# A change to a kernel

A Trainium2 kernel in raw Bass. Each change is traced through the code before it is run; then its result is given, and at the end why.

## The inputs

From the reference program:

~~~python
D_MODEL = 2048
BATCH = 1
SEQ = 256
DEPTH = 1
GRID_W = 64
CTX_LEN = 256
D_MIX = D_MODEL
GDN_HEADS = 8
GDN_DK = 128
GDN_DV = 128
GDN_W = GDN_HEADS * GDN_DV
FOURIER_W = D_MIX - GDN_W
FOURIER_GROUPS = 8
FOURIER_GC = FOURIER_W // FOURIER_GROUPS
CONV_K = 5
CHUNK = 64
D_FF = 5632
N_MOD = 9
RMS_EPS = 1e-6
L2_EPS = 1e-6
DT_MIN = 1e-3
DT_MAX = 1e-1
P_IN = 4 * GDN_W + 4 * GDN_HEADS + FOURIER_W
kernel_name = 'hybrid_gdn_fnet_macaron_prefix'
_drawn_inputs = setup_inputs
def setup_inputs(seed: int = 0) -> dict:
    key = jax.random.key(seed)
    ks = jax.random.split(key, 24)
    f32 = jnp.float32
    nrm = lambda kk, shape, fan: jax.random.normal(kk, shape, f32) * (fan ** -0.5)
    gain = lambda kk, shape: 1.0 + 0.02 * jax.random.normal(kk, shape, f32)
    dt = jnp.exp(jax.random.uniform(ks[14], (DEPTH, 2, GDN_HEADS), f32, math.log(DT_MIN), math.log(DT_MAX)))
    return {
        'x': jax.random.normal(ks[0], (BATCH, SEQ, D_MODEL), f32),
        'c': jax.random.normal(ks[1], (BATCH, D_MODEL), f32),
        'ctx': jax.random.normal(ks[2], (BATCH, CTX_LEN, D_MODEL), f32),
        'c_ctx': jax.random.normal(ks[3], (D_MODEL,), f32),
        'w_mod': 0.5 * nrm(ks[4], (DEPTH, D_MODEL, N_MOD * D_MODEL), D_MODEL),
        'b_mod': 0.02 * jax.random.normal(ks[5], (DEPTH, N_MOD * D_MODEL), f32),
        'g_pre': gain(ks[6], (DEPTH, 3, D_MODEL)),
        'g_post': gain(ks[7], (DEPTH, 3, D_MODEL)),
        'w1_gate': nrm(ks[8], (DEPTH, D_MODEL, D_FF), D_MODEL),
        'w1_up': nrm(ks[9], (DEPTH, D_MODEL, D_FF), D_MODEL),
        'w1_down': nrm(ks[10], (DEPTH, D_FF, D_MODEL), D_FF),
        'w_in': nrm(ks[11], (DEPTH, D_MODEL, P_IN), D_MODEL),
        'conv_w': nrm(ks[12], (DEPTH, CONV_K, 3 * GDN_W), CONV_K),
        'a_log': jnp.log(jax.random.uniform(ks[13], (DEPTH, 2, GDN_HEADS), f32, 1.0, 16.0)),
        'dt_bias': dt + jnp.log(-jnp.expm1(-dt)),
        'g_onorm': gain(ks[15], (DEPTH, GDN_DV)),
        'w_out': nrm(ks[16], (DEPTH, D_MIX, D_MODEL), D_MIX),
        'w2_gate': nrm(ks[17], (DEPTH, D_MODEL, D_FF), D_MODEL),
        'w2_up': nrm(ks[18], (DEPTH, D_MODEL, D_FF), D_MODEL),
        'w2_down': nrm(ks[19], (DEPTH, D_FF, D_MODEL), D_FF),
    }
def setup_inputs(seed=0):
    import zlib
    import numpy as np
    out = dict(_drawn_inputs(seed))
    spreads = {}
    factors = {'c_ctx': 3.379, 'g_pre': 5.954, 'g_post': 7.649, 'g_onorm': 8.0}
    for name, (base, spread) in spreads.items():
        noise = np.random.default_rng([zlib.crc32(name.encode()), seed]).standard_normal(out[name].shape)
        drawn = base * np.exp(spread * noise) if base else spread * noise
        out[name] = __import__('jax').numpy.asarray(drawn.astype(out[name].dtype))
    for name, factor in factors.items():
        out[name] = (out[name] * factor).astype(out[name].dtype)
    return out
~~~

## The kernel

This version passes the check below. Parts that the changes do not touch are left out, as marked.

~~~python
from contextlib import ExitStack
import numpy as np
import concourse.bass as bass
from concourse import mybir
F32 = mybir.dt.float32
F32R = mybir.dt.float32r
ALU = mybir.AluOpType
ACT = mybir.ActivationFunctionType
ds = bass.ds
P = 128
D = 2048
KT = D // P
CTX = 256
SEQ = 256
TOK = CTX + SEQ
DFF = 5632
HEADS = 8
# ... lines 18 to 21 left out
CHUNK = 64
STEPS = TOK // CHUNK
LSTEPS = SEQ // CHUNK
# ... lines 25 to 55 left out
S_F = Segment(S_Z, 2, PAT_IN)
S_OUT = Segment(S_F, 4, PAT_IN)
S_F2 = Segment(S_OUT, ROUNDS - 1, PAT_B)
# ... lines 59 to 65 stand in the diff
def conv_total(n):
    return 16 * min(n + 1, KV_PAIRS) + 8 * max(0, n + 1 - KV_PAIRS)
def pair_bank(n):
# ... lines 69 to 74 left out
def shape_constants():
# ... lines 76 to 93 left out
    c2 = np.concatenate([x.astype(np.float64) for x in masks] + [np.cos(pc), np.sin(pc), cos_t, sin_t], 1)
    return c1, c2.astype(np.float32)
def build_layer(nc, x, c, ctx, c_ctx, w_mod, b_mod, g_pre, g_post, w1_gate, w1_up, w1_down, w_in, conv_w,
                a_log, dt_bias, g_onorm, w_out, w2_gate, w2_up, w2_down, const1, const2, out):
    with ExitStack() as es:
# ... lines 99 to 107 left out
        def sb(name, shape, offset, dt=F32):
            size = int(np.prod(shape[1:])) * 4
            assert offset % 32 == 0 and offset + size <= R_END, name
            return nc.alloc_sbuf_tensor_at(name, shape, dt, offset=offset)
# ... lines 112 to 160 left out
        R_LATE = cb.at
# ... lines 162 to 170 left out
        c2 = ra("c2", [P, C2_COLS])
        g_T = ra("g_T", [P, 2, STEPS, CHUNK])
        g_S = ra("g_S", [P, 2, STEPS, CHUNK])
        g_Y = ra("g_Y", [P, STEPS, CHUNK])
        rp = Bump(R_PARTS, R_TMP)
        kbg = rp("kbg", [P, STEPS, P])
        vb = rp("vb", [P, STEPS, P])
        n_mat = rp("n_mat", [P, STEPS, CHUNK])
        d_mat = rp("d_mat", [P, STEPS, CHUNK])
        n_T = rp("n_T", [P, 2, STEPS, CHUNK])
# ... lines 181 to 184 left out
        gam_row = rp("gam_row", [P, 2, LSTEPS, CHUNK])
        rx = Bump(R_XN + 32768, R_ACC)
        kd = rx("kd", [P, 2, STEPS, P])
        pT = rx("pT", [P, 2, LSTEPS, P])
        qg = rx("qg", [P, 2, 2, LSTEPS, CHUNK])
        wT = rx("wT", [P, STEPS, P])
        vt = rx("vt", [P, STEPS, P])
# ... lines 192 to 194 left out
        r_o = rx("r_o", [P, SEQ])
        o_out = rx("o_out", [P, SEQ])
        f_mid = rx("f_mid", [P, 2, 2 * P])
# ... lines 198 to 206 stand in the diff
        xn_f = sb("xn_f", [P, KT, TOK], R_XN)
# ... lines 208 to 214 stand in the diff
        def flat(ap):
            return ap.rearrange("p a b -> p (a b)")
        def grp(ap, g):
# ... lines 218 to 220 left out
        def every(m):
            return m.unsqueeze(1).to_broadcast([P, STEPS, m.shape[1]])
# ... lines 223 to 232 left out
        B_Y, B_XT, B_X, B_A, B_B, B_S0, B_S1, B_O = range(8)
        ps = es.enter_context(nc.psum_tensor("ps", [P, 8, 512], F32))
        def sem(name):
            return es.enter_context(nc.semaphore(name))
        vec_in, c1_in, x_re, c2_in, out_sem = sem("vec_in"), sem("c1_in"), sem("x_re"), sem("c2_in"), sem("out_sem")
        x_landed = [sem(f"x_landed{n}") for n in range(4)]
        raw_landed = [sem(f"raw_landed{n}") for n in range(RAW_SLOTS)]
        raw_free = [sem(f"raw_free{n}") for n in range(RAW_SLOTS)]
        hi_ready = sem("hi_ready")
        even_ready = sem("even_ready")
        units_done = sem("units_done")
        vecs_T, vecs_ok, c_ok, mod_T, mod_ok, mod_copied = (
            sem("vecs_T"), sem("vecs_ok"), sem("c_ok"), sem("mod_T"), sem("mod_ok"), sem("mod_copied"))
        cpad_zero = sem("cpad_zero")
        ssq_ok, ms_ok, root_ok, rb_ok, x_scaled, xT_ok, xT_used = (
            sem("ssq_ok"), sem("ms_ok"), sem("root_ok"), sem("rb_ok"), sem("x_scaled"), sem("xT_ok"), sem("xT_used"))
        v_ok, v_hi, xn_ok = sem("v_ok"), sem("v_hi"), sem("xn_ok")
        sq_ok, sq_used, gated, x_ok, scaled, consts_ok = (
            sem("sq_ok"), sem("sq_used"), sem("gated"), sem("x_ok"), sem("scaled"), sem("consts_ok"))
        kept = sem("kept")
        silu_ok, h_ok, h_hi, h_split, down_tile, down_added = (
            sem("silu_ok"), sem("h_ok"), sem("h_hi"), sem("h_split"), sem("down_tile"), sem("down_added"))
        in_copied = sem("in_copied")
        def chunk_src(w, rows, r0, n_rows, col, n_cols):
            return w[0].rearrange("(k p) n -> p k n", p=P)[:, ds(r0, n_rows), ds(col, n_cols)]
        mod_half, scaled_ctx = sem("mod_half"), sem("scaled_ctx")
# ... lines 259 to 269 stand in the diff
        }
        hs = {k: sem(k) for k in PER}
# ... lines 272 to 277 stand in the diff
                                      "ab_me", "ab_g", "ab_b", "ab_ea", "abT", "abT_ok", "gcum", "gexp", "ab_bg")}
        class Head:
            def __init__(self, eng, h):
                self.eng, self.h = eng, h
            def wait(self, name, n=None):
                self.eng.wait_ge(hs[name], self.h * PER[name] + (PER[name] if n is None else n))
            def last(self, *names):
                self.ago(1, *names)
            def ago(self, back_by, *names):
                if self.h >= back_by:
                    for name in names:
                        self.eng.wait_ge(hs[name], (self.h - back_by + 1) * PER[name])
# ... lines 290 to 293 left out
        def _(sp):
            def load(seg, i, n, src):
# ... lines 296 to 298 left out
                sp.wait_ge(raw_free[slot], per * i + lap + 1)
                k = src.shape[1] if len(src.shape) == 3 else 1
                dst = raw[:, slot, :].rearrange("p (k n) -> p k n", k=k)
                sp.dma_start(dst, src).then_inc(raw_landed[slot], 16)
# ... lines 303 to 321 left out
            for t in range(4):
                src = (ctx if t < 2 else x)[0, (t % 2) * P:(t % 2 + 1) * P, :]
                sp.dma_start(x_in[:, t, :], src).then_inc(x_landed[t], 16)
# ... lines 325 to 343 left out
            with sp.Fori(0, 2) as i:
                load_pairs(S_Q, i, w_in, 0)
            with sp.Fori(0, 2) as i:
                load_pairs(S_Z, i, w_in, 3072)
            with sp.Fori(0, 2) as i:
                load_pairs(S_F, i, w_in, 4096 + 4 * HEADS)
# ... lines 350 to 356 stand in the diff
            with sp.Fori(0, S_OUT.iters) as i:
                load_pairs(S_OUT, i, w_out, 0)
            with sp.Fori(0, S_F2.iters) as i:
                load_round(S_F2, i, i, None, w2_gate, w2_up, w2_down)
            load_round(S_F2L, 0, ROUNDS - 1, None, w2_gate, w2_up, w2_down)
            for t in range(2):
                sp.wait_ge(out_copied, 4 * (t + 1))
                sp.dma_start(out[0, t * P:(t + 1) * P, :], out_rows[:, t, :]).then_inc(out_sem, 16)
            sp.wait_ge(out_sem, 32)
        @block.gpsimd
        def _(pool):
# ... lines 368 to 375 left out
            for t in range(4):
                src = (ctx if t < 2 else x)[0, (t % 2) * P:(t % 2 + 1) * P, :]
# ... lines 378 to 396 stand in the diff
                nc.scalar.activation(ab_e, ab_e, ACT.Exp, scale=-1.0).then_inc(A["ab_e"], 1)
                nc.scalar.activation(ealog[:], alog[:], ACT.Exp).then_inc(A["ab_ea"], 1)
# ... lines 399 to 401 left out
            if part == 2:
                act.wait_ge(A["ab_m"], 1)
                nc.scalar.activation(ab_ln, ab_ln, ACT.Exp).then_inc(A["ab_me"], 1)
            if part == 3:
                act.wait_ge(A["gcum"], 1)
                nc.scalar.activation(sc_all[:, K_GAMMA:N_SC].rearrange("p k h s -> p (k h s)"),
                                     ps[:, 6, 0:256], ACT.Exp).then_inc(A["gexp"], 1)
        def mixer_act(act, split_first):
            def decays(a):
                a.wait("e_mm")
                a.last("n_half")
                nc.scalar.activation(flat(d_mat[:]), ps[:, B_A, :], ACT.Exp).then_inc(hs["e_exp"], 1)
# ... lines 414 to 431 stand in the diff
                m.last("p_half")
                nc.scalar.activation(flat(dT[:]), ps[:, B_A, 0:SEQ], ACT.Exp).then_inc(hs["dT_exp"], 1)
            def fnet_mid(m):
                m.wait("f_a")
                m.last("f_b")
                nc.scalar.activation(flat(f_mid[:]), ps[:, B_A, :], ACT.Copy).then_inc(hs["f_mid_ok"], 1)
            def fnet_hi(m):
                m.wait("f_v")
                nc.scalar.activation(flat(xn2[:, 0, m.h + HEADS:m.h + HEADS + 1, :]), f_out[:], ACT.Copy)\
                    .then_inc(hs["f_hi"], 1)
            def w_out_of(m):
                m.wait("w_mm")
                m.last("oT_mm")
                for half, rows in enumerate(HALVES):
                    nc.scalar.activation(wT[:, :, rows],
                                         ps[:, B_XT + half, :].rearrange("p (s c) -> p s c", c=CHUNK),
                                         ACT.Copy).then_inc(hs["w_ok"], 1)
            def vt_out_of(m, g):
                m.wait("vt_mm", g + 1)
                m.last("u_ok")
                nc.scalar.activation(flat(grp(vt, g)), ps[:, (B_Y, B_XT)[g], :], ACT.Copy).then_inc(hs["vt_ok"], 1)
# ... lines 453 to 456 left out
            def out_root(b):
                b.wait("oss_mm")
                b.last("o_n1")
                nc.scalar.activation(r_o[:], ps[:, B_O, SEQ:2 * SEQ], ACT.Ln, scale=1.0 / P, bias=eps_b)\
                    .then_inc(hs["oss_ln"], 1)
                b.wait("oss_ln")
                nc.scalar.activation(r_o[:], r_o[:], ACT.Exp, scale=-0.5).then_inc(hs["oss_inv"], 1)
            def out_hi(b):
                b.wait("o_n2")
                nc.scalar.activation(flat(xn2[:, 0, b.h:b.h + 1, :]), o_out[:], ACT.Copy).then_inc(hs["o_hi"], 1)
# ... lines 467 to 496 stand in the diff
                n = len(seg.pattern) if j == len(seg.at) else seg.at[j]
                p = seg.pos + n
# ... lines 499 to 504 left out
                nc.scalar.activation(parts[:, unit % PART_SLOTS, 0, :], raw[:, slot, b * UNIT:(b + 1) * UNIT],
                                     ACT.Copy).then_inc(hi_ready, 1)
            def ffn_round(seg, i, G, N, gpart, row=None, last=False, j0=0):
                ubase = PART_SLOTS + 2 * (seg.weight + j0) + 2 * len(seg.at) * i
                for u in range(24):
                    if u in (8, 16):
                        s = u // 8 - 1
                        act.wait_ge(h_ok, 2 * G + s + 2)
                        nc.scalar.activation(gpart[:, 0, 2 * s:2 * s + 2, :], h_f32[:, :, 0:N],
                                             ACT.Copy).then_inc(h_hi, 1)
# ... lines 515 to 522 left out
                    if row is not None and u == 20:
                        act.wait_ge(mod_mm, row - 1)
                        act.wait_ge(mod_ok, row + 7)
                        nc.scalar.activation(mod_row[:], ps[:, 7, :], ACT.Copy).then_inc(mod_copied, 1)
# ... lines 527 to 646 left out
            def evict(n, N):
# ... lines 648 to 654 left out
                if n >= CONV_PAIRS:
                    t = 2 * (n - KV_PAIRS)
                    nc.scalar.activation(qzf[:, t:t + 2, :], ps[:, bank:bank + 2, 0:N],
                                         ACT.Silu if n < Z_PAIRS else ACT.Copy).then_inc(proj_copied, 1)
# ... lines 659 to 664 left out
            def norm_root(h):
# ... lines 666 to 674 left out
                nc.scalar.activation(r_k, r_k, ACT.Exp, scale=-0.5).then_inc(nr_ok, 1)
                nc.scalar.activation(r_q, r_q, ACT.Exp, scale=-0.5, bias=lnp_b).then_inc(nr_ok, 1)
            act.wait_ge(const_ok, 2)
            for n, (seg, i, pr) in enumerate(PROJ):
# ... lines 679 to 681 left out
                for uu in range(4):
# ... lines 683 to 686 left out
                        gates_act(act, ((8, 1), (8, 3), (9, 2), (11, 1)).index((n, uu)))
                    v = 4 * (n - Z_PAIRS) + uu
# ... lines 689 to 694 stand in the diff
                act.wait_ge(units_done, PART_SLOTS + 2 * seg.weight + 8 * i + 4 * pr + 4)
                evict(n, N)
# ... lines 697 to 699 left out
            norm_root(HEADS - 1)
            def split_first():
                act.wait_ge(hs["p_ok"], HEADS * PER["p_ok"])
                act.wait_ge(hs["qg_ok"], HEADS)
                act.wait_ge(hs["vt_mm"], HEADS * PER["vt_mm"])
                for b in range(2):
                    unit = 2 * S_OUT.weight + b
                    act.wait_ge(raw_landed[S_OUT.pos % RAW_SLOTS], 16 * (S_OUT.pos // RAW_SLOTS + 1))
                    nc.scalar.activation(parts[:, unit % PART_SLOTS, 0, :],
                                         raw[:, S_OUT.pos % RAW_SLOTS, b * UNIT:(b + 1) * UNIT],
                                         ACT.Copy).then_inc(hi_ready, 1)
# ... lines 711 to 725 left out
        def gates_dve(dve, part):
# ... lines 727 to 761 left out
            if part == 6:
                dve.wait_ge(A["gexp"], 1)
# ... lines 764 to 767 left out
        def mixer_dve(dve, split_first):
# ... lines 769 to 776 left out
            def chunk_half(a):
                a.wait("e_exp")
                a.wait("kk_mm")
                a.last("nT_mm")
                nc.vector.tensor_tensor(flat(n_mat[:]), flat(d_mat[:]), ps[:, B_B, :], ALU.mult).then_inc(hs["n_half"], 1)
            def chunk_matrix(a):
                a.wait("sb_ok")
                a.wait("n_half")
# ... lines 785 to 796 stand in the diff
                S = g_S[:, a.h % 2]
                nc.vector.tensor_tensor(S, n_T[:, a.h % 2], every(M1T), ALU.mult).then_inc(hs["s_half"], 1)
                a.wait("s_half")
                nc.vector.tensor_tensor(S, every(PAIR_ID), S, ALU.subtract).then_inc(hs["s_init"], 1)
            def token_k(m, g, part):
                src = ps[:, (B_A, B_B)[g], :].rearrange("p (s c) -> p s c", s=4)
                if part == 0:
                    m.wait("kT", g + 1)
                    m.ago(2, "dh_mm")
                    nc.vector.tensor_tensor(grp(kd[:, m.h % 2], g), src, coef(m, K_KD, g), ALU.mult)\
                        .then_inc(hs["kd_ok"], 1)
                else:
                    m.last("w_mm")
                    nc.vector.tensor_tensor(grp(kbg, g), src, coef(m, K_BG, g), ALU.mult).then_inc(hs["kbg_ok"], 1)
            def level_Y(m, lv):
                m.wait("y_mm", lv + 1)
# ... lines 813 to 825 stand in the diff
                    m.wait("s_ok", lv)
                else:
                    m.wait("s_init")
                S = flat(g_S[:, m.h % 2])
                nc.vector.tensor_tensor(S, S, ps[:, B_X, :], ALU.subtract).then_inc(hs["s_ok"], 1)
            def query_gates(m):
                m.wait("gam_exp")
                m.ago(2, "oT_mm")
                q4 = qzf[:, m.h, :].rearrange("p (c j) -> p c j", j=CHUNK)
                nc.vector.tensor_tensor(qg[:, m.h % 2], gam_row[:],
                                        q4.unsqueeze(1).to_broadcast([P, 2, LSTEPS, CHUNK]), ALU.mult)\
                    .then_inc(hs["qg_ok"], 1)
            def query_half(m):
                m.wait("dT_exp")
                m.wait("qk_mm")
                nc.vector.tensor_tensor(flat(p_h[:]), flat(dT[:]), ps[:, B_B, 0:SEQ], ALU.mult).then_inc(hs["p_half"], 1)
            def query_matrix(m):
                m.wait("p_half")
                m.ago(2, "oT_mm")
                low, high = HALVES
                for rows, t, src in ((low, slice(0, 4), p_h[low]), (high, slice(0, 3), p_h[high, 2::-1, :]),
                                     (high, slice(3, 4), p_h[high, 3:4, :])):
                    nc.vector.tensor_tensor(pT[rows, m.h % 2, t, rows], src,
                                            P_INCL[rows].unsqueeze(1).to_broadcast([CHUNK, src.shape[1], CHUNK]),
                                            ALU.mult).then_inc(hs["p_ok"], 1)
            def fnet_out(m):
                m.wait("f_b")
                m.last("f_hi")
                nc.vector.tensor_copy(f_out[:], ps[:, B_B, 0:SEQ]).then_inc(hs["f_v"], 1)
# ... lines 855 to 859 left out
            def scan_u(b, s):
                b.wait("wh_mm", s)
                nc.vector.tensor_tensor(u_buf[:, s % 2, :], vt[:, s, :], ps[:, B_S0, 256:256 + P], ALU.subtract)\
                    .then_inc(hs["u_ok"], 1)
            def scan_state(b, s):
                b.wait("dh_mm", s + 1)
                if s == 0:
                    nc.vector.tensor_copy(st[:], ps[:, B_S0:B_S1 + 1, 0:P]).then_inc(hs["st_ok"], 1)
                    return
                b.wait("st_ok", 2 * s - 1)
                for d, c_ in enumerate((s, high_block(back(s)))):
                    nc.vector.scalar_tensor_tensor(st[:, d, :], st[:, d, :],
                                                   sc_all[:, K_LASTF + d, b.h, c_:c_ + 1], ps[:, B_S0 + d, 0:P],
                                                   ALU.mult, ALU.add).then_inc(hs["st_ok"], 1)
            def output(b):
                b.wait("oss_inv")
                b.last("o_hi")
                nc.vector.scalar_tensor_tensor(o_out[:], ps[:, B_O, 0:SEQ], onorm[:, 0:1], r_o[:],
                                               ALU.mult, ALU.mult).then_inc(hs["o_n1"], 1)
                b.wait("o_n1")
                nc.vector.tensor_tensor(o_out[:], o_out[:], qzf[:, HEADS + b.h, :], ALU.mult)\
                    .then_inc(hs["o_n2"], 1)
            def output_lo(b):
                b.wait("o_hi")
                nc.vector.tensor_tensor(flat(xn2[:, 1, b.h:b.h + 1, :]), o_out[:],
                                        flat(xn2[:, 0, b.h:b.h + 1, :]).bitcast(F32), ALU.subtract)\
                    .then_inc(hs["o_lo"], 1)
            dve.wait_ge(units_done, PART_SLOTS + 2 * S_OUT.weight)
# ... lines 888 to 905 stand in the diff
                            scan_state(b, s)
                        if s == 2:
                            split_first()
                    output(b)
                    output_lo(b)
# ... lines 911 to 913 left out
                if b:
                    scan_state(b, 0)
# ... lines 916 to 982 stand in the diff
            own_n = [0]
            def link(ins):
# ... lines 985 to 1001 left out
            def mac(seg, i, n, k, both):
# ... lines 1003 to 1008 left out
                for s in range(0 if both else 1, 2):
                    if k == 0:
                        ins = nc.vector.tensor_scalar(macc[:, s, :], raw[:, slot, :], cs[:, k, s:s + 1], None, ALU.mult)
                    else:
                        ins = nc.vector.scalar_tensor_tensor(macc[:, s, :], raw[:, slot, :], cs[:, k, s:s + 1],
# ... lines 1014 to 1081 left out
            def place_mod(row):
                dve.wait_ge(mod_T, row + 7)
                src = ps[:, 5, :].rearrange("p (j c t) -> p t c j", c=4, t=32)
                for s in range(2):
                    ins = nc.vector.tensor_tensor(
# ... lines 1087 to 1178 left out
            def pre(r, N, a, dst):
# ... lines 1180 to 1187 left out
                for k in range(KT):
                    for s in range(s0, 2):
                        c0 = (s - s0) * SEQ
                        ins = nc.vector.scalar_tensor_tensor(a[:, k, c0:c0 + SEQ], a[:, k, c0:c0 + SEQ],
# ... lines 1192 to 1265 left out
        def gates_pe(pe, part):
            A = ab_sem
# ... lines 1268 to 1280 left out
            if part == 1:
                pe.wait_ge(A["abT_ok"], 4)
                pe.wait_ge(masks_in, 16)
# ... lines 1284 to 1287 left out
        def mixer_pe(pe):
            def mm(o, lhsT, rhs, start=True, stop=True):
                return nc.tensor.matmul(o, lhsT, rhs, start=start, stop=stop)
            def inc(ins, name):
                ins.then_inc(hs[name], 1)
            def pair_mm(bank, col, lhsT, rhs, width=CHUNK):
                for rows in HALVES:
                    last = mm(ps[rows, bank, col:col + width], lhsT[rows], rhs[rows])
# ... lines 1296 to 1306 stand in the diff
                inc(last, "kk_mm")
            def token_tiles(bank, tile, g):
                for n in range(3):
                    t0 = 256 * g + CHUNK * n
                    nc.tensor.transpose(ps[:, bank, P * n:P * n + P], kv[:, tile, t0:t0 + P], ident)
                for rows, c_ in zip(HALVES, (4 * g + 3, 4 * g)):
                    last = mm(ps[rows, bank, 3 * P:4 * P], k_chunk(tile, c_), ident)
                return last
            def token_k(m, g, a):
                if g == 0:
                    if a:
                        a.wait("e_exp")
                    m.last("f_mid_ok")
                    m.wait("nT_ok")
                else:
                    if a:
# ... lines 1323 to 1364 stand in the diff
            def fnet_positions(m):
                m.wait("f_mid_ok")
                m.wait("p_half")
                for n, (f, t) in enumerate(((0, 0), (0, 1), (1, 0), (1, 1))):
                    last = mm(ps[:, B_B, 0:SEQ], f_mid[:, t, P * f:P * f + P], dft_t[:, f, t, :], n == 0, n == 3)
                inc(last, "f_b")
            def y_level(m, lv):
                if lv:
                    m.wait("t_ok", lv)
                    m.wait("y_ok", lv)
                else:
                    m.wait("t_init")
                    m.last("vt_ok")
                    m.wait("nT_ok")
# ... lines 1379 to 1397 stand in the diff
            def solve_w(m):
                m.wait("s_ok")
                m.wait("t_ok")
                m.wait("kbg_ok")
                for s in range(STEPS):
                    for half, c_ in enumerate((s, high_block(back(s)))):
# ... lines 1404 to 1407 left out
            def solve_v(m, g):
                m.wait("vb_ok")
                if g:
                    m.wait("w_ok")
# ... lines 1412 to 1417 left out
            def scan_read(b, s):
                b.wait("st_ok", 2 * s - 1)
                mm(ps[0:64, B_S0, 256:256 + P], wT[:, s, 0:64], st[:, 0, :])
                inc(mm(ps[64:128, B_S0, 256:256 + P], wT[:, s, 64:128], st[:, 1, :]), "wh_mm")
                if s >= 4:
                    t = s - 4
                    if t == 0:
                        b.wait("qg_ok")
                        b.last("o_n1")
                    for d, c_ in enumerate((t, LSTEPS - 1 - t)):
                        mm(ps[:, B_O, CHUNK * c_:CHUNK * c_ + CHUNK], st[:, d, :], qg[:, b.h % 2, d, c_, :],
                           t == 0 and d == 0, False)
            def scan_write(b, s):
                if s:
                    b.wait("u_ok", s)
                    u = u_buf[:, s % 2, :]
                else:
                    b.wait("vt_ok")
                    b.wait("w_ok")
                    b.wait("kd_ok")
                    b.last("u_ok", "st_ok")
                    u = vt[:, 0, :]
                if s < STEPS - 1:
                    mm(ps[:, B_S0, 0:P], kd[0:64, b.h % 2, s, :], u[0:64])
                    last = mm(ps[:, B_S1, 0:P], kd[64:128, b.h % 2, high_block(back(s)), :], u[64:128])
                if s >= 4:
                    t = s - 4
                    b.wait("p_ok")
                    o = ps[:, B_O, 0:SEQ].rearrange("p (c j) -> p c j", j=CHUNK)
                    if t < 2:
                        last = mm(o[:, t:4 - t:3 - 2 * t, :], u, pT[:, b.h % 2, t, :], False, False)
                    else:
                        mm(o[:, t, :], u, pT[:, b.h % 2, t, 0:CHUNK], False, False)
                        last = mm(o[:, 3 - t, :], u, pT[:, b.h % 2, t, CHUNK:P], False, t == 3)
                inc(last, "dh_mm" if s < STEPS - 1 else "oT_mm")
            def out_sums(b):
                b.wait("osq")
                inc(mm(ps[:, B_O, SEQ:2 * SEQ], ones, sq_o[:]), "oss_mm")
            pe.wait_ge(norm_ok, 2 * HEADS)
# ... lines 1457 to 1463 stand in the diff
                    decay_sums(a)
                    products_k(a)
                if b:
# ... lines 1467 to 1473 stand in the diff
                            scan_write(b, s)
                        out_sums(b)
                    continue
                y_level(m, 0)
# ... lines 1478 to 1527 stand in the diff
                    scan_write(b, 7)
                fnet_positions(m)
# ... lines 1530 to 1535 left out
        def _(pe):
# ... lines 1537 to 1726 left out
            for n, (seg, i, pr) in enumerate(PROJ):
                N, a = (TOK, xn) if n < KV_PAIRS else (SEQ, lat)
                was = n - 3
# ... lines 1730 to 1743 left out
                            pe.wait_ge(ab_sem["gexp"], 1)
# ... lines 1745 to 1794 left out
~~~

## The check

Each version is built for the chip and then run in the instruction-level simulator with its race detector on. The run must end, and the outputs must be finite and agree with the reference within bounds. A version can fail by a data race, a semaphore race, a deadlock, NaN or inf, wrong values, a read of memory that it has not written, or a refusal by the build. The simulator fills memory that was never written with NaN and refuses most reads of bytes that still belong to an earlier tile.

## Change 1, to the kernel above

~~~diff
--- before.py
+++ after.py
@@ -59,7 +59,8 @@
 S_F2L = Segment(S_F2, 1, PAT_B)
 N_FULL = 4
 N_PAIR = 10
-C2_COLS = N_PAIR * CHUNK + 2 * P + 4 * SEQ
+N_EARLY = 5
+C2_COLS = (N_PAIR - N_EARLY) * CHUNK + 2 * P + 4 * SEQ
 PROJ = ([(S_KV, n // 2, n % 2) for n in range(8)] + [(S_Q, n // 2, n % 2) for n in range(4)]
         + [(S_Z, n // 2, n % 2) for n in range(4)] + [(S_F, n // 2, n % 2) for n in range(4)])
 KV_PAIRS, CONV_PAIRS, Z_PAIRS = 8, 12, 16
@@ -198,9 +199,9 @@
         f_out = rx("f_out", [P, SEQ])
         mask = [masks4[:, n, :] for n in range(N_FULL)]
         INCL = mask[0]
-        pair_mask = [c2[:, n * CHUNK:(n + 1) * CHUNK] for n in range(N_PAIR)]
-        PAIR_ID, P_INCL, P_STRICT, M1, M1T = pair_mask[:5]
-        LEVEL = pair_mask[5:]
+        early = sb("early", [P, N_EARLY, CHUNK], R_LATE + 4 * P)
+        PAIR_ID, P_INCL, P_STRICT, _, M1T = (early[:, n, :] for n in range(N_EARLY))
+        LEVEL = [c2[:, n * CHUNK:(n + 1) * CHUNK] for n in range(N_PAIR - N_EARLY)]
         cv = sb("cv", [P, 4, TOK], R_QZ + 8192)
         gate_buf = sb("gate_buf", [32, 4, TOK], R_QZ)
         ab_x, ab_e, ab_w, ab_ln = (gate_buf[:, n, :] for n in range(4))
@@ -208,7 +209,7 @@
         def spare(n):
             return xn_f[:, 2 * n:2 * n + 2, 0:CTX]
         eps_b, lnp_b = ssq[:, 0:1], ssq[:, 1:2]
-        C_DFT = N_PAIR * CHUNK
+        C_DFT = (N_PAIR - N_EARLY) * CHUNK
         dft_c = c2[:, C_DFT:C_DFT + 2 * P]
         dft_t = c2[:, C_DFT + 2 * P:].rearrange("p (f t n) -> p f t n", f=2, t=2)
         HALVES = (slice(0, CHUNK), slice(CHUNK, P))
@@ -259,11 +260,11 @@
         xt_ok, pick_ok, mac_ctx, mod_mm = sem("xt_ok"), sem("pick_ok"), sem("mac_ctx"), sem("mod_mm")
         PER = {
             "gm_ok": 1, "e_mm": 1, "e_exp": 1, "kk_mm": 1, "sb_ok": 1, "n_half": 1, "n_ok": 1, "nT_mm": 1, "nT_ok": 1,
-            "t_half": 1, "t_init": 1, "s_half": 1, "s_init": 1,
+            "t_init": 1, "s_half": 1, "s_init": 1,
             "kT": 2, "kd_ok": 2, "kbg_ok": 2, "vT": 2, "vb_ok": 8, "gam_mm": 1, "gam_exp": 1, "qg_ok": 1, "dT_mm": 1,
             "dT_exp": 1, "qk_mm": 1, "p_half": 1, "p_ok": 3, "f_a": 1, "f_mid_ok": 1, "f_b": 1, "f_v": 1, "f_hi": 1,
             "f_lo": 1,
-            "y_mm": 5, "y_ok": 5, "xt_mm": 4, "x_mm": 5, "t_ok": 4, "s_ok": 5, "w_mm": 1, "w_ok": 2, "vt_mm": 2,
+            "y_mm": 5, "y_ok": 5, "x_mm": 5, "t_ok": 4, "s_ok": 5, "w_mm": 1, "w_ok": 2, "vt_mm": 2,
             "vt_ok": 2,
             "wh_mm": 7, "u_ok": 7, "dh_mm": 7, "st_ok": 13, "oT_mm": 1, "osq": 1, "oss_mm": 1, "oss_ln": 1,
             "oss_inv": 1, "o_n1": 1, "o_n2": 1, "o_hi": 1, "o_lo": 1,
@@ -272,6 +273,7 @@
         center_ok, conv_op, tile_ok, proj_copied, masks_in, const_ok, pz_ok = (
             sem("center_ok"), sem("conv_op"), sem("tile_ok"), sem("proj_copied"), sem("masks_in"), sem("const_ok"),
             sem("pz_ok"))
+        early_in = sem("early_in")
         nsq_ok, nss_mm, nln_ok, nr_ok, norm_ok = sem("nsq_ok"), sem("nss_mm"), sem("nln_ok"), sem("nr_ok"), sem("norm_ok")
         out_copied, out_T = sem("out_copied"), sem("out_T")
         ab_sem = {k: sem(k) for k in ("ab_x", "ab_abs", "ab_e", "ab_ln", "ab_w", "ab_r0", "ab_rw", "ab_r", "ab_sp", "ab_m",
@@ -350,7 +352,7 @@
             for slot in range(RAW_SLOTS):
                 p = S_OUT.pos + (slot - S_OUT.pos) % RAW_SLOTS
                 sp.wait_ge(raw_free[slot], p // RAW_SLOTS + 1)
-            sp.dma_start(c2[:], const2[:, N_FULL * P:]).then_inc(c2_in, 16)
+            sp.dma_start(c2[:], const2[:, N_FULL * P + N_EARLY * CHUNK:]).then_inc(c2_in, 16)
             sp.wait_ge(hs["vt_mm"], HEADS * PER["vt_mm"])
             sp.wait_ge(hs["s_ok"], HEADS * PER["s_ok"])
             sp.wait_ge(hs["p_ok"], HEADS * PER["p_ok"])
@@ -378,19 +380,23 @@
                 pool.dma_start(x_again[:, t, :], src).then_inc(x_re, 16)
             pool.wait_ge(mod_ok, 16)
             pool.dma_start(masks4[:].rearrange("p n c -> p (n c)"), const2[:, 0:N_FULL * P]).then_inc(masks_in, 16)
+            pool.wait_ge(ab_sem["gexp"], 1)
+            pool.dma_start(early[:].rearrange("p n c -> p (n c)"),
+                           const2[:, N_FULL * P:N_FULL * P + N_EARLY * CHUNK]).then_inc(early_in, 16)
             def strict_beta(a):
                 a.last("n_ok")
                 nc.gpsimd.tensor_tensor(strict_b[:], every(P_STRICT),
                                         sc_all[:, K_BETA, a.h, :].unsqueeze(2).to_broadcast([P, STEPS, CHUNK]),
                                         ALU.mult).then_inc(hs["sb_ok"], 1)
             pool.wait_ge(units_done, PART_SLOTS + 2 * S_OUT.weight)
-            pool.wait_ge(c2_in, 16)
+            pool.wait_ge(early_in, 16)
             pool.wait_ge(ab_sem["abT_ok"], 4)
             for h in range(HEADS):
                 strict_beta(Head(pool, h))
         def gates_act(act, part):
             A = ab_sem
             if part == 0:
+                nc.scalar.preload_act_table_set("natural_log_exp_and_others")
                 act.wait_ge(A["ab_x"], 1)
                 nc.scalar.activation(ab_e, ab_x, ACT.Abs).then_inc(A["ab_abs"], 1)
                 act.wait_ge(A["ab_abs"], 1)
@@ -414,18 +420,18 @@
             def transposed(a):
                 a.wait("nT_mm")
                 a.ago(2, "y_mm", "s_half")
-                nc.scalar.activation(flat(n_T[:, a.h % 2]), ps[:, B_A, :], ACT.Copy).then_inc(hs["nT_ok"], 1)
+                nc.scalar.activation(flat(n_T[:, a.h % 2]), ps[:, B_B, :], ACT.Copy).then_inc(hs["nT_ok"], 1)
             def values(m, g):
                 m.wait("vT", g + 1)
                 m.last("vt_mm")
                 for c_ in range(4):
-                    nc.scalar.activation(vb[:, 4 * g + c_, :], ps[:, B_B, P * c_:P * c_ + P], ACT.Copy,
+                    nc.scalar.activation(vb[:, 4 * g + c_, :], ps[:, B_A, P * c_:P * c_ + P], ACT.Copy,
                                          scale=sc_all[:, K_BETA, m.h, 4 * g + c_:4 * g + c_ + 1])\
                         .then_inc(hs["vb_ok"], 1)
             def gamma_rows(m):
                 m.wait("gam_mm")
                 m.last("qg_ok")
-                nc.scalar.activation(gam_row[:].rearrange("p d c j -> p (d c j)"), ps[:, B_A, :], ACT.Exp)\
+                nc.scalar.activation(gam_row[:].rearrange("p d c j -> p (d c j)"), ps[:, B_B, :], ACT.Exp)\
                     .then_inc(hs["gam_exp"], 1)
             def query_decays(m):
                 m.wait("dT_mm")
@@ -467,30 +473,33 @@
             act.wait_ge(norm_ok, 2 * HEADS)
             for i in range(-1, HEADS + 1):
                 a, m, b = heads_of(act, i)
+                was = Head(act, i - 2) if i >= 2 else None
                 if a:
                     decays(a)
+                if was:
+                    out_root(was)
+                    out_hi(was)
+                if m:
+                    query_decays(m)
                 if a:
                     transposed(a)
                 if m:
                     values(m, 0)
                     gamma_rows(m)
                     values(m, 1)
-                    query_decays(m)
                     fnet_mid(m)
                 if i == HEADS:
                     split_first()
                 if b:
                     out_squares(b)
                 if m:
+                    fnet_hi(m)
                     w_out_of(m)
                     vt_out_of(m, 0)
-                if b:
-                    out_root(b)
-                if m:
                     vt_out_of(m, 1)
-                    fnet_hi(m)
-                if b:
-                    out_hi(b)
+            last = Head(act, HEADS - 1)
+            out_root(last)
+            out_hi(last)
         @block.scalar
         def _(act):
             def split_hi(seg, i, j, b):
@@ -689,6 +698,7 @@
                     if v >= 0 and v % 2 == 0:
                         if v == 0:
                             act.wait_ge(tile_ok, CONV_PAIRS)
+                            nc.scalar.preload_act_table_set("natural_log_exp_and_others")
                         norm_squares(v // 2)
                         if v:
                             norm_root(v // 2 - 1)
@@ -785,12 +795,8 @@
                 nc.vector.tensor_tensor(flat(n_mat[:]), flat(n_mat[:]), flat(strict_b[:]), ALU.mult)\
                     .then_inc(hs["n_ok"], 1)
             def start_T(a):
-                a.wait("n_ok")
-                a.ago(2, "vt_mm")
-                T = g_T[:, a.h % 2]
-                nc.vector.tensor_tensor(T, n_mat[:], every(M1), ALU.mult).then_inc(hs["t_half"], 1)
-                a.wait("t_half")
-                nc.vector.tensor_tensor(T, every(PAIR_ID), T, ALU.subtract).then_inc(hs["t_init"], 1)
+                a.wait("s_init")
+                nc.vector.transpose(flat(g_T[:, a.h % 2]), flat(g_S[:, a.h % 2])).then_inc(hs["t_init"], 1)
             def start_S(a):
                 a.wait("nT_ok")
                 a.ago(2, "vt_mm")
@@ -813,13 +819,8 @@
                 nc.vector.tensor_tensor(g_Y[:], ps[:, B_Y, :].rearrange("p (s c) -> p s c", c=CHUNK), every(LEVEL[lv]),
                                         ALU.mult).then_inc(hs["y_ok"], 1)
             def level_T(m, lv):
-                m.wait("xt_mm", lv + 1)
-                if lv:
-                    m.wait("t_ok", lv)
-                else:
-                    m.wait("t_init")
-                T = flat(g_T[:, m.h % 2])
-                nc.vector.tensor_tensor(T, T, ps[:, B_XT, :], ALU.subtract).then_inc(hs["t_ok"], 1)
+                m.wait("s_ok", lv + 1)
+                nc.vector.transpose(flat(g_T[:, m.h % 2]), flat(g_S[:, m.h % 2])).then_inc(hs["t_ok"], 1)
             def level_S(m, lv):
                 m.wait("x_mm", lv + 1)
                 if lv:
@@ -888,18 +889,18 @@
             dve.wait_ge(norm_ok, 2 * HEADS)
             dve.wait_ge(proj_copied, len(PROJ) - CONV_PAIRS)
             dve.wait_ge(tile_ok, CONV_PAIRS)
-            dve.wait_ge(c2_in, 16)
-            dve.wait_ge(masks_in, 16)
-            nc.vector.memset(pT[:], 0.0).then_inc(pz_ok, 1)
+            dve.wait_ge(early_in, 16)
             gates(0)
             gates(1)
-            dve.wait_ge(pz_ok, 1)
             for i in range(-1, HEADS + 1):
                 a, m, b = heads_of(dve, i)
+                was = Head(dve, i - 2) if i >= 2 else None
                 if b:
                     b.wait("vt_ok")
                 if i == HEADS:
                     scan_state(b, 0)
+                    output(was)
+                    output_lo(was)
                     for s in range(1, STEPS):
                         scan_u(b, s)
                         if s < STEPS - 1:
@@ -916,67 +917,70 @@
                 if a:
                     chunk_matrix(a)
                 if not m:
+                    start_S(a)
                     start_T(a)
-                    start_S(a)
+                    nc.vector.memset(pT[:], 0.0).then_inc(pz_ok, 1)
+                    dve.wait_ge(pz_ok, 1)
+                    dve.wait_ge(c2_in, 16)
                     continue
+                if was:
+                    output(was)
+                    output_lo(was)
                 level_Y(m, 0)
                 if b:
                     scan_u(b, 1)
                 token_k(m, 0, 0)
                 token_k(m, 0, 1)
+                level_S(m, 0)
+                if b:
+                    scan_state(b, 1)
                 level_T(m, 0)
-                if b:
-                    scan_state(b, 1)
                 token_k(m, 1, 0)
                 token_k(m, 1, 1)
-                level_S(m, 0)
                 if b:
                     scan_u(b, 2)
                 level_Y(m, 1)
                 if b:
                     scan_state(b, 2)
+                level_S(m, 1)
+                if b:
+                    scan_u(b, 3)
+                level_T(m, 1)
+                if b:
+                    scan_state(b, 3)
+                level_Y(m, 2)
+                if b:
+                    scan_u(b, 4)
+                if a:
+                    start_S(a)
+                level_S(m, 2)
+                level_T(m, 2)
+                if b:
+                    scan_state(b, 4)
+                query_gates(m)
+                if b:
+                    scan_u(b, 5)
+                level_Y(m, 3)
+                if b:
+                    scan_state(b, 5)
                 if a:
                     start_T(a)
-                level_T(m, 1)
-                if b:
-                    scan_u(b, 3)
-                level_S(m, 1)
-                if b:
-                    scan_state(b, 3)
-                if a:
-                    start_S(a)
-                level_Y(m, 2)
-                if b:
-                    scan_u(b, 4)
-                level_T(m, 2)
-                if b:
-                    scan_state(b, 4)
-                level_S(m, 2)
-                if b:
-                    scan_u(b, 5)
-                level_Y(m, 3)
-                if b:
-                    scan_state(b, 5)
-                query_gates(m)
+                level_S(m, 3)
+                if b:
+                    scan_u(b, 6)
                 level_T(m, 3)
-                if b:
-                    scan_u(b, 6)
-                level_S(m, 3)
+                query_half(m)
                 if b:
                     scan_state(b, 6)
+                query_matrix(m)
                 level_Y(m, 4)
                 if b:
                     scan_u(b, 7)
-                query_half(m)
-                level_S(m, 4)
-                query_matrix(m)
-                fnet_out(m)
                 if i + 2 < HEADS:
                     gates(i + 2)
+                level_S(m, 4)
+                fnet_out(m)
                 fnet_lo(m)
-                if b:
-                    output(b)
-                    output_lo(b)
         @block.vector
         def _(dve):
             own = sem("dve_own")
@@ -1296,11 +1300,12 @@
                 return last
             def decay_sums(a):
                 a.wait("gm_ok")
-                a.last("nT_ok")
+                a.last("e_exp")
                 a.ago(2, "f_mid_ok")
                 inc(mm(ps[:, B_A, :], INCL, flat(gm[:, a.h % 2])), "e_mm")
             def products_k(a):
                 a.ago(2, "f_v")
+                a.last("nT_ok")
                 for s in range(STEPS):
                     for rows, c_ in zip(HALVES, (s, high_chunk(s))):
                         last = mm(ps[rows, B_B, CHUNK * s:CHUNK * s + CHUNK], k_chunk(a.h, c_), k_chunk(a.h, c_))
@@ -1323,42 +1328,42 @@
                         a.wait("n_half")
                     m.last("f_v")
                 inc(token_tiles((B_A, B_B)[g], m.h, g), "kT")
-            def transposed(a):
+            def transposed(a, m):
                 a.wait("n_ok")
-                if a.h:
-                    a.eng.wait_ge(hs["kbg_ok"], (a.h - 1) * PER["kbg_ok"] + 1)
+                if m:
+                    m.wait("kbg_ok", 2)
                 for s in range(STEPS):
-                    last = pair_mm(B_A, CHUNK * s, n_mat[:, s, :], PAIR_ID)
+                    last = pair_mm(B_B, CHUNK * s, n_mat[:, s, :], PAIR_ID)
                 inc(last, "nT_mm")
             def token_v(m, g):
                 if g == 0:
-                    m.wait("kbg_ok", 2)
+                    m.wait("dT_exp")
                 else:
                     m.wait("vb_ok", 4)
-                inc(token_tiles(B_B, HEADS + m.h, g), "vT")
+                inc(token_tiles(B_A, HEADS + m.h, g), "vT")
             def gamma_rows(m, a):
-                m.wait("kbg_ok", 1)
+                m.wait("kbg_ok", 2)
                 if a:
                     a.wait("nT_ok")
                 for c_ in range(LSTEPS):
                     g1 = sc_all[:, K_G, m.h, 4 + c_:5 + c_].to_broadcast([P, P])
                     step = 4 + (c_ + 1) % 4 - c_
-                    o = ps[:, B_A, :].rearrange("p (n j) -> p n j", j=CHUNK)[:, c_:c_ + step + 1:step, :]
+                    o = ps[:, B_B, :].rearrange("p (n j) -> p n j", j=CHUNK)[:, c_:c_ + step + 1:step, :]
                     last = mm(o, g1, INCL)
                 inc(last, "gam_mm")
             def query_decays(m):
-                m.wait("gam_exp")
+                m.wait("kbg_ok", 1)
                 for c_ in range(LSTEPS):
                     last = pair_mm(B_A, CHUNK * c_, gm[:, m.h % 2, 4 + c_, :], P_INCL)
                 inc(last, "dT_mm")
             def products_q(m):
-                m.wait("vb_ok", 8)
+                m.wait("gam_exp")
                 for n in range(LSTEPS):
                     for rows, c_ in zip(HALVES, (n, high_chunk(n))):
                         last = mm(ps[rows, B_B, CHUNK * n:CHUNK * n + CHUNK], k_chunk(m.h, 4 + c_), q_chunk(m.h, c_))
                 inc(last, "qk_mm")
             def fnet_channels(m):
-                m.wait("dT_exp")
+                m.wait("vb_ok", 8)
                 for t in range(2):
                     last = mm(ps[:, B_A, 256 * t:256 * t + 256], qzf[:, 2 * HEADS + m.h, P * t:P * t + P], dft_c)
                 inc(last, "f_a")
@@ -1379,19 +1384,12 @@
                 for s in range(STEPS):
                     last = pair_mm(B_Y, CHUNK * s, n_T[:, m.h % 2, s, :], g_T[:, m.h % 2, s, :])
                 inc(last, "y_mm")
-            def xt_level(m, lv):
+            def x_level(m, lv):
                 m.wait("y_ok", lv + 1)
                 if lv:
                     m.wait("s_ok", lv)
                 else:
                     m.wait("s_init")
-                for s in range(STEPS):
-                    last = pair_mm(B_XT, CHUNK * s, g_S[:, m.h % 2, s, :], g_Y[:, s, :])
-                inc(last, "xt_mm")
-            def x_level(m, lv):
-                if lv == 4:
-                    m.wait("y_ok", 5)
-                    m.wait("s_ok", 4)
                 for s in range(STEPS):
                     last = pair_mm(B_X, CHUNK * s, g_Y[:, s, :], g_S[:, m.h % 2, s, :])
                 inc(last, "x_mm")
@@ -1457,7 +1455,6 @@
             pe.wait_ge(nln_ok, 2 * HEADS)
             pe.wait_ge(tile_ok, CONV_PAIRS)
             pe.wait_ge(proj_copied, len(PROJ) - CONV_PAIRS)
-            pe.wait_ge(pz_ok, 1)
             for i in range(-1, HEADS + 1):
                 a, m, b = heads_of(pe, i)
                 if a:
@@ -1467,7 +1464,7 @@
                     scan_write(b, 0)
                 if not m:
                     if a:
-                        transposed(a)
+                        transposed(a, None)
                     else:
                         for s in range(1, STEPS):
                             scan_read(b, s)
@@ -1478,50 +1475,46 @@
                 if b:
                     scan_read(b, 1)
                 token_k(m, 0, a)
+                x_level(m, 0)
+                if b:
+                    scan_write(b, 1)
                 token_k(m, 1, a)
-                xt_level(m, 0)
-                if b:
-                    scan_write(b, 1)
-                x_level(m, 0)
                 if b:
                     scan_read(b, 2)
                 y_level(m, 1)
                 if b:
                     scan_write(b, 2)
+                query_decays(m)
+                x_level(m, 1)
+                if b:
+                    scan_read(b, 3)
                 if a:
-                    transposed(a)
-                xt_level(m, 1)
-                if b:
-                    scan_read(b, 3)
-                x_level(m, 1)
+                    transposed(a, m)
                 if b:
                     scan_write(b, 3)
                 y_level(m, 2)
                 if b:
                     scan_read(b, 4)
+                x_level(m, 2)
                 token_v(m, 0)
+                if b:
+                    scan_write(b, 4)
                 gamma_rows(m, a)
-                xt_level(m, 2)
-                if b:
-                    scan_write(b, 4)
-                x_level(m, 2)
                 if b:
                     scan_read(b, 5)
                 y_level(m, 3)
                 if b:
                     scan_write(b, 5)
+                x_level(m, 3)
                 token_v(m, 1)
-                query_decays(m)
-                xt_level(m, 3)
                 if b:
                     scan_read(b, 6)
-                x_level(m, 3)
+                products_q(m)
                 if b:
                     scan_write(b, 6)
                 y_level(m, 4)
                 if b:
                     scan_read(b, 7)
-                products_q(m)
                 fnet_channels(m)
                 x_level(m, 4)
                 if b:
~~~

### Trace

1. Inventory, in diff order.
- Constants: `N_EARLY = 5`; `C2_COLS` falls from 1920 to 1600.
- SBUF: `early` [P,5,64] at `R_LATE + 4 * P`; `LEVEL` and `C_DFT` move down by 320 columns; the name `M1` goes.
- Semaphores: `t_half` and `xt_mm` go, `early_in` comes.
- SP: the `c2` DMA starts 320 columns later in `const2`.
- Pool: an `early` DMA after `gexp`; `strict_beta` is gated by `early_in` instead of `c2_in`.
- ACT: two table preloads; `transposed` and `gamma_rows` read B_B, `values` reads B_A; `out_root`/`out_hi` run one iteration later (`was`).
- DVE: T comes from `nc.vector.transpose` of S; the `masks_in` wait goes; `pT` memset and the `c2_in` wait move into i = -1; `output` moves to `was`; reordering.
- PE: `xt_level` goes, `x_level` gains waits, B_A and B_B uses swap, the `pz_ok` wait goes, reordering.

2. Constants. `const2` is 4*128 mask columns, 640 pair columns, 256 and 1024. `early` takes 512:832, and `c2` takes 832 onward, which is 320+256+1024 = 1600. `LEVEL` n is column n*64 of `c2`, formerly pair mask 5+n; `C_DFT` = 320. The five early names keep their old order, with M1 replaced by `_`. All agree.

3. Does `nc.vector.transpose(flat(g_T...), flat(g_S...))` give the transpose needed? The Trainium skill's VectorE page says that this engine transposes 32x32 blocks independently, never one 128x128. Each matrix is 64x64, in a half of the partitions. With blocks [[A,B],[C,D]], the result is [[A',B'],[C',D']], right only if B = C, which holds when both are 0. `start_T` sees PAIR_ID minus the M1T part. The five `LEVEL` masks follow it, and doubling from 2 to 64 fits exactly five levels: 4, 8, 16, 32, 64. The mask construction is left out, so this size sequence is inferred. `level_T` runs for lv 0, 1, 2, 3 only (`"t_ok": 4`); after lv 3, S is block diagonal with 32x32 blocks. Level 4 fills the off-diagonal block, and nothing transposes S after it. Input and output are both SBUF fp32.

4. Is the algebra unchanged? `y_level` gives N T. The old XT was S'Y = T N T, and X is Y'S, its transpose. So T minus XT is the transpose of S minus X, and copying S transposed into T replaces the old update.

5. Order of S and T. `level_S` waits `x_mm` lv+1; `level_T` waits `s_ok` lv+1 before reading S. The old T is still being read by `y_level(lv)`? DVE has passed `level_Y(lv)`, which waits `y_mm` lv+1. Can S be overwritten while the transpose reads it? `level_S(lv+1)` needs `x_mm` lv+2, whose Y needed `t_ok` lv+1. At the start, `start_T` waits `s_init`, and `y_level` 0 waits `t_init`. For reuse of g_T by the head two later, `start_S` has waited `vt_mm` on the same queue before `s_init`. The same-engine read-after-write that the VectorE page warns of is therefore covered by semaphores.

6. B_A in PE order, iteration i (a = i+1, m = i):
- `decay_sums` waits `f_mid_ok` of head a-2, the last reader.
- `token_k` 0 waits a's `e_exp`.
- `query_decays` waits `kbg_ok` 1, after both DVE reads.
- `token_v` 0 waits `dT_exp`; `token_v` 1 waits `vb_ok` 4.
- `fnet_channels` waits `vb_ok` 8.
Every writer waits for the reader before it.

7. B_B:
- `products_k` waits `f_v` of a-2.
- `token_k` 1 waits a's `n_half`.
- `transposed` waits `n_ok` and m's `kbg_ok` 2.
- `gamma_rows` waits a's `nT_ok`; at i = 7, without a, `kbg_ok` 2 suffices.
- `products_q` waits `gam_exp`.
- `fnet_positions` waits `p_half`.
At i = -1 `transposed(a, None)` has `n_ok`, after `n_half`. The swap leaves no unguarded bank.

8. B_XT and B_X without `xt_level`. `solve_w` now makes B_XT's first write of each head; its previous reader is `vt_out_of` g = 1. `y_level` 0 waits `m.last("vt_ok")`, earlier on PE. B_X at level lv waits `s_ok` lv.

9. Deadlock, i = -1. DVE runs gates 0 and 1, n_mat, then `start_S`, which needs `nT_ok`: PE issues `transposed` after `n_ok`, and ACT goes from `decays` to `transposed`. Then `s_init`, `t_init`, memset and `c2_in`; SP needs only `raw_free`, from work already done.

10. Deadlock, middle trip i = 3 (a 4, m 3, b 2, was 1). ACT reaches `out_root(1)` after `decays(4)`; `oss_mm` for head 1 belongs to the previous trip. DVE passes chunk work, needing only `e_exp`, `kk_mm` and `sb_ok`, then `output(1)`; ACT's `out_hi` gives `o_hi`, and DVE continues. PE: Y0 → x0 → `scan_write` 1 (`u_ok` 1) → `scan_read` 2 (`st_ok` 3, after `scan_state` 1). `query_gates` needs `gam_exp`: PE's `gamma_rows` follows `scan_write` 4, which needs `u_ok` 4, issued before. `query_half` needs `qk_mm`, issued after `scan_read` 6 (`st_ok` 11, from `scan_state` 5). `level_S` 4 needs x4, before `scan_write` 7. ACT's earlier `fnet_hi` needs `f_v`, which needs no later ACT work. No cycle appears.

11. Last trip, i = 8: was = 6. DVE does `scan_state(7,0)`, `output(6)`, then the scan; PE's `scan_read` 4 waits `o_n1` of head 6, already issued. ACT does head 6, `split_first`, squares of 7, then the tail handles head 7. Heads 0 to 7 each occur once.

12. Dropped waits. `masks_in`: PE part 1 of the gates waits it before `gcum`, hence before `gexp`, which the pool awaits before `early`; so `early_in` covers it. `pz_ok` on PE: the first PE write waits `gm_ok`, after DVE's entry waits; `pT` is read after `p_ok`, which follows DVE's own `pz_ok` wait. `c2_in`: `LEVEL` is read on DVE after its wait, and PE reads `dft_c` only after `y_ok` from that point on.

13. Does `start_S` before `c2_in` write g_S over raw data still in use? The `ra` allocator's base is left out, but the later S_OUT load waits suggest raw slots. DVE first waits `units_done` at `PART_SLOTS + 2 * S_OUT.weight`, the PE consumption of every earlier unit, so the splits reading raw have finished and their loads landed. The shrink of c2 moves g_T and g_S down 1280 bytes inside that region.

14. `early`: 1280 bytes at `R_LATE` + 512, written after `gexp`. Readers are covered: pool and DVE wait `early_in`; PE reads PAIR_ID after `n_ok` and P_INCL after `kbg_ok`. Who else owns those bytes? Lines 162 to 170 are left out, so overlap cannot be decided here; the `gexp` wait fits a region freed by then. `preload_act_table_set` is a builder call that the Trainium skill does not describe; by the ScalarE page such a load changes only the active set.

15. Weighing. No printed line yields a fault. The riskiest new access is the blockwise transpose into g_T, closed by `"t_ok": 4`, stopping before the 64-wide level; next is the placement of `early`, resting on unseen lines. The forecast is a pass, with overlap at `R_LATE` the main remaining doubt.

Verdict before the run: it passes the check (chance of passing: 80 in 100).

### Result

The version passed the check. It also gave the right result on a Trainium2 chip.

## Why change 1 passed

A near version deadlocked:

~~~text
DeadlockException: Deadlock detected!
simulate(): machine quiescent with 14 timeline(s) still parked — deadlock:
  Core 0: PE waits for DVE, DVE waits for ACT, ACT waits for PE.
  The program has branches, so an instruction said to be still to come may never run.
  Core 0: PE is stuck at I-11690 (EventSemaphore, just before kernel.py:1294): pz_ok (Sem216) is 0 and must be >= 1. DVE I-4838 (Memset, kernel.py:922) would add 1, but comes 7 instructions after I-4827, where DVE is stuck.
  Core 0: DVE is stuck at I-4827 (EventSemaphore, just before kernel.py:791): e_exp (Sem159) is 0
~~~

From that version to this one:

~~~diff
--- before.py
+++ after.py
@@ -1456,5 +1456,4 @@
             pe.wait_ge(tile_ok, CONV_PAIRS)
             pe.wait_ge(proj_copied, len(PROJ) - CONV_PAIRS)
-            pe.wait_ge(pz_ok, 1)
             for i in range(-1, HEADS + 1):
                 a, m, b = heads_of(pe, i)
~~~

The easiest place to break is the start of the mixer, where this change moves `nc.vector.memset(pT[:], 0.0).then_inc(pz_ok, 1)` behind `start_T(a)` in trip i = -1. The near version differs by one line, `pe.wait_ge(pz_ok, 1)` before PE's loop, and its run deadlocked.

The message puts PE at that wait, with `pz_ok` 0, and the memset (I-4838) 7 instructions after I-4827, where DVE waits for `e_exp`. The code closes the ring: `chunk_half` needs `e_exp`, which ACT gives in `decays` after `a.wait("e_mm")`, and `e_mm` comes from PE's `decay_sums`, behind the wait. The message names ACT waiting for PE; `e_mm` as its semaphore is likely.

In the kernel before the change the same PE wait was safe, because DVE issued the memset before its loop, ahead of any `e_exp` wait.

Without the wait, PE still cannot read `pT` early. DVE passes `dve.wait_ge(pz_ok, 1)` before `query_matrix` writes `pT` and increments `p_ok`, and `scan_write` has `b.wait("p_ok")` before its `pT` matmuls. The deciding rule comes from the code and the message: an engine must not wait for an increment that lies behind its own later work.

The trace in hindsight. The forecast was right. Step 9 decided it, walking trip i = -1 from `decays` to the memset, and step 12 closed the `pT` read through `p_ok`; neither said that keeping PE's `pz_ok` wait would form a cycle.

Step 10 is false in "needing only `e_exp`, `kk_mm` and `sb_ok`": `chunk_half` also has `a.last("nT_mm")`, and `chunk_matrix` waits `n_half`. Both are met, so no cycle follows.

Step 3's mask sizes, step 13's raw region and step 14's place for `early` rested on left-out lines. The simulator pass and the right result on a chip speak for all three; no run isolates them.

To carry over. When a change moves an initialising write later on one engine, look for waits on its semaphore at the head of other engines' queues: check that the write does not itself need work behind such a wait, and that a later semaphore still orders the first read.
